# A change to a kernel

A Trainium2 kernel in raw Bass. Each change is traced through the code before it is run; then its result is given, and at the end why.

## The inputs

From the reference program:

~~~python
D_MODEL = 1024
BATCH = 1
SEQ = 2048
DEPTH = 1
DEC_BATCH = 8
DEC_SEQ = 1
PAST_LEN = 16384
PAGE_SIZE = 128
D_POOL = D_MODEL // 2
N_POOL_GROUPS = 4
POOL_GROUP_DIM = D_POOL // N_POOL_GROUPS
POOL_WINDOWS = (2, 4, 8, 16)
POOL_BUF = max(POOL_WINDOWS) - 1
D_SGU = D_MODEL // 2
SGU_HEADS = 4
SGU_HEAD_DIM = D_SGU // SGU_HEADS
CHUNK = 128
D_MIX = D_POOL + D_SGU
D_IN = D_POOL + 2 * D_SGU
N_GROUPS = 4
EXPERTS_PER_GROUP = 8
N_EXPERTS = N_GROUPS * EXPERTS_PER_GROUP
TOP_K_INNER = 2
D_EXPERT = 512
DISPATCH_BLOCK = 128
DEEPNORM_ALPHA = (2.0 * DEPTH) ** 0.25
DEEPNORM_BETA = (8.0 * DEPTH) ** -0.25
LN_EPS = 1e-5
kernel_name = "hymba_pool_sgu_hmoe_deepnorm_adaln_step"
_drawn_inputs = setup_inputs
def setup_inputs(seed: int = 0) -> dict:
    key = jax.random.key(seed)
    ks = jax.random.split(key, 32)
    nrm = lambda k, s, sc: jax.random.normal(k, s, jnp.float32) * sc
    Dm = D_MODEL
    return {
        "x_prompt": nrm(ks[0], (BATCH, SEQ, Dm), 1.0),
        "x_sample": nrm(ks[1], (DEC_BATCH, DEC_SEQ, Dm), 1.0),
        "state_pool": nrm(ks[2], (DEPTH, DEC_BATCH, POOL_BUF, D_POOL), 1.0),
        "c_prompt": nrm(ks[3], (BATCH, Dm), 1.0),
        "c_sample": nrm(ks[4], (DEC_BATCH, Dm), 1.0),
        "w_ada": nrm(ks[5], (DEPTH, Dm, 6 * Dm), 0.1 * Dm ** -0.5),
        "b_ada": nrm(ks[6], (DEPTH, 6 * Dm), 0.01),
        "w_in": nrm(ks[7], (DEPTH, Dm, D_IN), Dm ** -0.5),
        "pool_w": nrm(ks[8], (DEPTH, N_POOL_GROUPS, POOL_GROUP_DIM, POOL_GROUP_DIM), POOL_GROUP_DIM ** -0.5),
        "pool_scale": 1.0 + nrm(ks[9], (DEPTH, D_POOL), 0.1),
        "sgu_norm_g": 1.0 + nrm(ks[10], (DEPTH, D_SGU), 0.1),
        "sgu_w": nrm(ks[11], (DEPTH, SGU_HEADS, CHUNK, CHUNK), CHUNK ** -0.5),
        "sgu_b": 1.0 + nrm(ks[12], (DEPTH, SGU_HEADS, CHUNK), 0.1),
        "w_out": nrm(ks[13], (DEPTH, D_MIX, Dm), DEEPNORM_BETA * D_MIX ** -0.5),
        "ln1_g": 1.0 + nrm(ks[14], (DEPTH, Dm), 0.05),
        "ln1_b": nrm(ks[15], (DEPTH, Dm), 0.02),
        "router_g_w": nrm(ks[16], (DEPTH, Dm, N_GROUPS), Dm ** -0.5),
        "router_g_b": nrm(ks[17], (DEPTH, N_GROUPS), 0.01),
        "router_e_w": nrm(ks[18], (DEPTH, Dm, N_EXPERTS), Dm ** -0.5),
        "router_e_b": nrm(ks[19], (DEPTH, N_EXPERTS), 0.01),
        "exp_w_gate": nrm(ks[20], (DEPTH, N_EXPERTS, Dm, D_EXPERT), Dm ** -0.5),
        "exp_w_up": nrm(ks[21], (DEPTH, N_EXPERTS, Dm, D_EXPERT), Dm ** -0.5),
        "exp_w_down": nrm(ks[22], (DEPTH, N_EXPERTS, D_EXPERT, Dm), DEEPNORM_BETA * D_EXPERT ** -0.5),
        "ln2_g": 1.0 + nrm(ks[23], (DEPTH, Dm), 0.05),
        "ln2_b": nrm(ks[24], (DEPTH, Dm), 0.02),
    }
def setup_inputs(seed=0):
    import zlib
    import numpy as np
    out = dict(_drawn_inputs(seed))
    spreads = {}
    factors = {'b_ada': 3.41, 'router_g_b': 24.829, 'router_e_b': 6.404, 'ln2_b': 2.847}
    for name, (base, spread) in spreads.items():
        noise = np.random.default_rng([zlib.crc32(name.encode()), seed]).standard_normal(out[name].shape)
        drawn = base * np.exp(spread * noise) if base else spread * noise
        out[name] = __import__('jax').numpy.asarray(drawn.astype(out[name].dtype))
    for name, factor in factors.items():
        out[name] = (out[name] * factor).astype(out[name].dtype)
    return out
~~~

## The kernel

This version passes the check below. Parts that the changes do not touch are left out, as marked.

~~~python
import concourse.bass as bass
from concourse import mybir
from contextlib import ExitStack
ALU = mybir.AluOpType
# ... lines 5 to 10 stand in the diff
ds = bass.ds
P = 128
BANK = 512
WINDOWS = (2, 4, 8, 16)
LN_EPS = 1e-5
ALPHA = 2.0 ** 0.25
BIG = 1.0e30
class Region:
    def __init__(self, nc, start, end):
        self.nc, self.at, self.end = nc, start, end
    def take(self, name, shape, dtype):
        n = mybir.dt.size(dtype)
        for s in shape[1:]:
            n *= s
        t = self.nc.alloc_sbuf_tensor_at(name, shape, dtype, offset=self.at)
        self.at += (n + 31) // 32 * 32
        assert self.at <= self.end, (name, self.at - self.end)
        return t
class Chain:
    def __init__(self, eng, sem):
        self.eng, self.sem, self.n = eng, sem, 0
# ... lines 32 to 34 left out
    def wait(self):
        self.eng.wait_ge(self.sem, self.n)
# ... lines 37 to 39 left out
    def restart(self):
        if self.n:
            self.wait()
            self.eng.sem_clear(self.sem)
            self.n = 0
def hybrid_trunk(nc, x_prompt, x_sample, state_pool, c_prompt, c_sample, w_ada, b_ada, w_in, pool_w, pool_scale,
# ... lines 46 to 48 left out
    SEQ, D = x_prompt.shape[1:]
    NS = x_sample.shape[0]
    NT = SEQ // P
    KD = D // P
    DP = state_pool.shape[3]
    BUF = state_pool.shape[2]
    NG = pool_w.shape[1]
    NH = sgu_w.shape[1]
    NRG = router_g_w.shape[2]
    NE = router_e_w.shape[2]
    EPG = NE // NRG
    FE = exp_w_gate.shape[3]
    KF = FE // P
    NC = NS + 1
    NA = 3
    NR = NRG + NE
    NTT = NT + 1
    MAXB = (2 * (SEQ + NS) - NE) // P + NE + 1
    PAIRS = (MAXB + 2) // 2
    NB = 2 * PAIRS + 2
    assert D == 8 * P and DP == BANK and FE == BANK and NG == NH == 4 and NT % 2 == 0 and NB <= P
# ... lines 70 to 72 left out
    gate_v = exp_w_gate[0].rearrange("e (k p) n -> e p k n", p=P)
    up_v = exp_w_up[0].rearrange("e (k p) n -> e p k n", p=P)
    down_v = exp_w_down[0].rearrange("e (k p) n -> e p k n", p=P)
# ... lines 76 to 80 left out
    with ctx:
        def sem(name):
            return ctx.enter_context(nc.semaphore(name))
        def psum(name, cols=BANK):
            return ctx.enter_context(nc.psum_tensor(name, [P, cols], F32))
        base = (nc.sbuf_base + 127) // 128 * 128
        last = Region(nc, base, base + 21504)
        MIX0 = last.end
        W0 = MIX0 + (NT * 8 * P + 8 * NS) * 4
        W1 = W0 + 3 * KD * FE * 4
        W2 = W1 + 3 * KD * FE * 4
        END = nc.sbuf_usable_end
        ident = last.take("ident", [P, P], F32)
        ones = last.take("ones", [P, P], BF16)
        before = last.take("before", [P, P], BF16)
        iota = last.take("iota", [P, P], F32)
        iota_i = last.take("iota_i", [P, P], I32)
        pcol = last.take("pcol", [P, 1], F32)
        eps = last.take("eps", [P, 1], F32)
        cT = last.take("cT", [P, KD, NC], F32)
        cT_k = last.take("cT_k", [P, NC], F32)
        acc = last.take("acc", [P, NA, BANK], F32)
        rw = last.take("rw", [P, KD, NR], F32)
        rb = last.take("rb", [P, NR], F32)
        picked = last.take("picked", [P, NTT, 2, NE], F32)
        rank = last.take("rank", [P, NTT, 2], F32)
        tops = last.take("tops", [P, NTT, 3, 8], F32)
        top = last.take("top", [P, 3, 8], F32)
        seen = last.take("seen", [P, NE], F32)
        seen_b = last.take("seen_b", [P, NE], BF16)
        wt = last.take("wt", [P, NTT, 2], F32)
        dest_i = last.take("dest_i", [P, NTT, 2], I32)
        cum_f = last.take("cum_f", [P, NE], F32)
        cum_i = last.take("cum_i", [1, NE], I32)
        blk_e = last.take("blk_e", [1, NB], I32)
        tok_i = last.take("tok_i", [P, NB], I32)
        mixT = nc.alloc_sbuf_tensor_at("mixT", [P, NT, KD, P], F32, offset=MIX0)
        mixT_s = nc.alloc_sbuf_tensor_at("mixT_s", [P, KD, NS], F32, offset=MIX0 + NT * 8 * P * 4)
        ada0 = nc.alloc_sbuf_tensor_at("ada0", [P, KD, 4 * BANK], F32, offset=MIX0)
        w_in_sb = nc.alloc_sbuf_tensor_at("w_in_sb", [P, KD, 3 * BANK], F32, offset=W0)
        r = Region(nc, W1, W2)
        x_t = [r.take(f"x_t{i}", [P, D], F32) for i in range(2)]
        h_t = r.take("h_t", [P, D], F32)
        hT = [r.take(f"hT{i}", [P, KD, P], F32) for i in range(2)]
# ... lines 125 to 144 left out
        r = Region(nc, W2, END)
        ada_st = [r.take(f"ada_st{i}", [P, 4 * BANK], F32) for i in range(2)]
# ... lines 147 to 149 left out
        r = Region(nc, W1, W2)
        wst_raw = nc.alloc_sbuf_tensor_at("wst_raw", [P, NH, P], F32, offset=W1)
        c_raw = nc.alloc_sbuf_tensor_at("c_raw", [NC, D], F32, offset=W1 + 4096)
# ... lines 153 to 155 left out
        for g in range(NG):
            hist[g] = nc.alloc_sbuf_tensor_at(f"hist{g}", [NS, hist_len[g], P], F32, offset=at)
            at += hist_len[g] * P * 4
        w_out_sb = nc.alloc_sbuf_tensor_at("w_out_sb", [P, KD, D], F32, offset=W0 + KD * FE * 4)
        r = Region(nc, W1, W2)
# ... lines 161 to 169 left out
        h2T = r.take("h2T", [P, KD, P], F32)
        small = Region(nc, W2, END)
        mix_cur = [small.take(f"mix_cur{i}", [P, KD, P], F32) for i in range(2)]
# ... lines 173 to 176 left out
        lgT = small.take("lgT", [P, P], F32)
        el = small.take("el", [P, NE], F32)
        gidx = small.take("gidx", [P, 8], U32)
        gidf = small.take("gidf", [P, 1], F32)
        gm = small.take("gm", [P, NRG], F32)
        eidx = small.take("eidx", [P, 8], U32)
# ... lines 183 to 189 stand in the diff
        nblk = r.take("nblk", [P, NE], F32)
        first = r.take("first", [P, NE], F32)
        zero = r.take("zero", [P, NE], F32)
        dest = r.take("dest", [P, NTT * 2], F32)
        lo_i = r.take("lo_i", [P, NTT * 2], I32)
        hi_i = r.take("hi_i", [P, NTT * 2], I32)
# ... lines 196 to 198 left out
        oh_hi = r.take("oh_hi", [P, NTT * 2, 2, NB], BF16)
        tile_f = r.take("tile_f", [P, NTT * 2], F32)
        cmp = r.take("cmp", [1, NB, NE], F32)
        blk_f = r.take("blk_f", [1, NB], F32)
        ex = r.take("ex", [P, NTT], F32)
        tok_a = r.take("tok_a", [P, 2, NB], F32)
# ... lines 205 to 217 stand in the diff
        ya = [r.take(f"ya{i}", [P, D], F32) for i in range(2)]
        yb = [r.take(f"yb{i}", [P, D], F32) for i in range(2)]
        xf = [r.take(f"xf{i}", [P, D], F32) for i in range(2)]
        fo = [r.take(f"fo{i}", [P, D], F32) for i in range(2)]
        f_a = r.take("f_a", [P, D], F32)
        f_b = [r.take(f"f_b{i}", [P, D], F32) for i in range(2)]
# ... lines 224 to 232 left out
        ps2 = [ctx.enter_context(nc.psum_tensor(f"ps2_{i}", [P, 2 * BANK], F32)) for i in range(4)]
        bank = [ps2[i // 2][:, (i % 2) * BANK:(i % 2 + 1) * BANK] for i in range(8)]
# ... lines 235 to 242 left out
        s_ada0 = [sem(f"ada0_loaded{k}") for k in range(KD)]
# ... lines 244 to 255 left out
        with nc.Block() as block:
            @block.sync
            def _(sp):
                sp.dma_start(c_raw[0:NS, :], c_sample).then_inc(s_c, 16)
                sp.dma_start(c_raw[NS:NC, :], c_prompt).then_inc(s_c, 16)
                for k in range(KD):
# ... lines 262 to 264 left out
                for j in range(4):
                    sp.dma_start(mod_d[:, j * BANK:(j + 1) * BANK], acc[32 * j:32 * j + NC, 0, :]).then_inc(s_mods, 16)
                sp.wait_ge(s_mods, 64)
            @block.scalar
            def _(act):
                act.dma_start(wst_raw[:, :, :], sgu_w[0].rearrange("h t s -> t h s")).then_inc(s_ws, 16)
                for g in range(NA):
                    for j in range(4):
                        at = (4 * g + j) * BANK
                        act.dma_start(acc[32 * j:32 * j + NC, g, :],
                                      row(b_ada[0, at:at + BANK], NC)).then_inc(s_small, 16)
# ... lines 276 to 292 left out
                nc.scalar.copy(cT[:, :, :], bank[0][:, 0:KD * NC].rearrange("p (k c) -> p k c", c=NC)).then_inc(s_cT, 1)
                act.wait_ge(s_wsp, 1)
                nc.scalar.copy(wsT[:, :, :], bank[1].rearrange("p (h s) -> p h s", s=P)).then_inc(s_wsT, 1)
            @block.gpsimd
            def _(pool):
# ... lines 298 to 301 left out
                for g, w in enumerate(WINDOWS):
                    ch.add(nc.gpsimd.memset(band[:, g, :], 1.0))
                    ch.add(nc.gpsimd.memset(bandp[:, g, :], 1.0 / w))
                ch.add(nc.gpsimd.iota(iota_i[:, :], pattern=[[1, P]], base=0, channel_multiplier=0))
# ... lines 306 to 315 left out
                ch.add(nc.gpsimd.affine_select(out=ident[:, :], in_=ident[:, :], compare_op=ALU.not_equal, fill=1.0,
                                               base=0, pattern=[[-1, P]], channel_multiplier=1))
                ch.add(nc.gpsimd.affine_select(out=before[:, :], in_=before[:, :], compare_op=ALU.is_gt, fill=0.0,
                                               base=0, pattern=[[1, P]], channel_multiplier=-1))
                for g, w in enumerate(WINDOWS):
                    ch.add(nc.gpsimd.affine_select(out=bandp[:, g, :], in_=bandp[:, g, :], compare_op=ALU.is_ge,
                                                   fill=0.0, base=w - 1 - P, pattern=[[-1, P]], channel_multiplier=1))
                    ch.link(nc.gpsimd.affine_select(out=band[:, g, :], in_=band[:, g, :], compare_op=ALU.is_ge,
                                                    fill=0.0, base=0, pattern=[[1, P]], channel_multiplier=-1))
                    ch.add(nc.gpsimd.affine_select(out=band[:, g, :], in_=band[:, g, :], compare_op=ALU.is_ge,
                                                   fill=0.0, base=w - 1, pattern=[[-1, P]], channel_multiplier=1))
                ch.wait()
                pool.sem_inc(s_const, 1)
                pool.wait_ge(s_wsT, 1)
                nc.gpsimd.affine_select(out=wsT[:, :, :], in_=wsT[:, :, :], compare_op=ALU.is_ge, fill=0.0,
                                        base=0, pattern=[[0, NH], [1, P]], channel_multiplier=-1).then_inc(s_const, 1)
# ... lines 332 to 334 left out
            def _(dve):
# ... lines 336 to 338 left out
                for g, w in enumerate(WINDOWS):
# ... lines 340 to 342 left out
                    ch.add(nc.vector.tensor_tensor(band0[:, g, :], band0[:, g, :], ident[:, :], ALU.subtract))
                    ch.add(nc.vector.scalar_tensor_tensor(band[:, g, :], band[:, g, :], 1.0 / w, ident[:, :],
                                                          ALU.mult, ALU.subtract))
# ... lines 346 to 351 left out
                dve.sem_inc(s_modr, 1)
# ... lines 353 to 406 left out
        with nc.Block() as block:
            @block.gpsimd
            def _(pool):
                with pool.Fori(0, (NB - NE) // 2) as i:
                    pool.dma_start(ye_d[ds((i * 2 + NE) * P, P), :], zrow[:, :]).then_inc(s_zf, 16)
                    pool.dma_start(ye_d[ds((i * 2 + NE + 1) * P, P), :], zrow[:, :]).then_inc(s_zf, 16)
# ... lines 413 to 415 left out
            def _(sp):
# ... lines 417 to 422 left out
                with sp.Fori(0, NT // 2 - 1) as i:
                    for b in range(2):
                        sp.wait_ge(s_h, i * 2 + b + 1)
                        sp.dma_start(x_t[b][:, :], xp[ds((i * 2 + b + 2) * P, P), :]).then_inc(s_x[b], 16)
                        sp.wait_ge(s_ad, i * 2 + b + 1)
                        sp.dma_start(ada_st[b][:, :], w_ada_v[ds(i + 1, 1), 1 + b].rearrange("a p n -> p (a n)")).then_inc(s_adal[b], 16)
# ... lines 429 to 444 left out
                for g in range(1, NA):
                    for j in range(4):
                        at = (4 * g + j) * BANK
                        sp.dma_start(mod_d[:, at:at + BANK], acc[32 * j:32 * j + NC, g, :]).then_inc(s_mods, 16)
# ... lines 449 to 452 left out
            def _(pe):
# ... lines 454 to 505 left out
                def tile(t, b, i):
                    pe.wait_ge(s_hT, t + 1)
                    lead = isinstance(t, int) and t == 0
# ... lines 509 to 560 left out
            def _(dve):
# ... lines 562 to 575 left out
                def gate(t):
# ... lines 577 to 585 left out
                    dve.sem_inc(s_g, 1)
                def add_unit(t, b):
# ... lines 588 to 592 left out
                    dve.sem_inc(s_aa, 1)
# ... lines 594 to 596 left out
                def head_norm(t, rows=P):
# ... lines 598 to 607 left out
                    dve.sem_inc(s_var, 1)
# ... lines 609 to 616 left out
                def tile(t, b, i):
                    lead = isinstance(t, int) and t == 0
# ... lines 619 to 655 left out
                for g, w in enumerate(WINDOWS):
                    q = slice(g * P, (g + 1) * P)
                    ch.add(nc.vector.scalar_tensor_tensor(g_sb[0:NS, q], g_sb[0:NS, q], 1.0 / w, p_s[0:NS, q],
                                                          ALU.mult, ALU.subtract))
                ch.wait()
                dve.sem_inc(s_hs, 1)
# ... lines 662 to 667 left out
                for h in range(NH):
                    q = slice(h * P, (h + 1) * P)
# ... lines 670 to 673 left out
                dve.sem_inc(s_smu, 1)
                ch.restart()
            @block.scalar
            def _(act):
                ch = Chain(act, s_cha)
                def save_p(t, b, rows=P):
# ... lines 680 to 682 left out
                    nc.scalar.copy(p_sb[b][0:rows, :], bank[2][0:rows, :]).then_inc(s_p, 1)
                def save_u(t, rows=P):
# ... lines 685 to 687 left out
                    nc.scalar.copy(u_sb[0:rows, :], bank[3][0:rows, :]).then_inc(s_u, 1)
                def save_a(t, n=P):
                    act.wait_ge(s_am, t + 1)
                    for g in range(NG):
                        if isinstance(t, int) and t == NT:
                            out = mixT_s[:, g, :]
                        else:
                            out = mixT[:, ds(t, 1), g, :].rearrange("p a c -> p (a c)")
                        ch.add(nc.scalar.activation(out, bank[7][:, g * n:(g + 1) * n], ACT.Copy, scale=psc[:, g:g + 1]))
                    ch.wait()
                    act.sem_inc(s_a, 1)
                def save_gT(t):
                    act.wait_ge(s_gTp, t + 1)
                    nc.scalar.copy(mixT[:, ds(t, 1), NG:NG + NH, :].rearrange("p a h c -> p (a h) c"),
                                   bank[5].rearrange("p (h c) -> p h c", h=NH)).then_inc(s_gT, 1)
                def save_hT(t, b, rows=P):
# ... lines 704 to 706 left out
                    nc.scalar.copy(hT[b][:, :, 0:rows],
                                   ps2[0][:, :].rearrange("p (k t) -> p k t", k=KD)[:, :, 0:rows]).then_inc(s_hT, 1)
# ... lines 709 to 711 left out
                def tile(t, b):
                    lead = isinstance(t, int) and t == 0
                    save_p(t, b)
                    save_u(t)
                    if not lead:
# ... lines 717 to 725 left out
                with act.Fori(1, NT // 2 - 1) as i:
# ... lines 727 to 738 left out
                nc.scalar.copy(mixT_s[:, NG:NG + NH, :],
# ... lines 740 to 759 left out
        s_lg = sem("logits_in_psum")
        s_lr = sem("logits_read")
        s_m = sem("mask_ready")
        s_rk = sem("rank_in_psum")
        s_rkr = sem("rank_read")
# ... lines 765 to 771 stand in the diff
                sp.dma_start(w_out_sb[:, :, :], w_out_v).then_inc(s_wo, 16)
                for t in range(2):
                    sp.dma_start(x_r[t][:, :], xp[t * P:(t + 1) * P, :]).then_inc(s_xr[t], 16)
                for dst, j in ((g1, 2), (sh2, 3), (sc2, 4)):
# ... lines 776 to 782 stand in the diff
                    sp.wait_ge(s_h2, t + 1)
                    sp.dma_start(h2_d[ds(t * P, P), :], h2[b][:, :]).then_inc(s_h2s[b], 16)
                with sp.Fori(0, NT // 2 - 1) as i:
                    for b in range(2):
                        t = i * 2 + b
                        sp.wait_ge(s_xu, t + 1)
                        sp.dma_start(x_r[b][:, :], xp[ds((t + 2) * P, P), :]).then_inc(s_xr[b], 16)
# ... lines 790 to 804 left out
            def _(pe):
                def project(t, b, half, rows=P):
                    if half == 0 and not (isinstance(t, int) and t < 2):
                        pe.wait_ge(s_mixr, t - 1)
                    for k in range(KD):
# ... lines 810 to 813 left out
                        ins = nc.tensor.matmul(ps2[b][0:rows, half * BANK:(half + 1) * BANK], m,
                                               w_out_sb[:, k, half * BANK:(half + 1) * BANK],
                                               start=(k == 0), stop=(k == KD - 1))
                    if half == 1:
                        ins.then_inc(s_mix, 1)
                def h2_transposes(t, b, rows=P):
# ... lines 820 to 822 left out
                    for k in range(KD):
                        ins = nc.tensor.transpose(ps2[2][:, k * P:k * P + rows], h2[b][0:rows, k * P:(k + 1) * P],
                                                  ident[0:rows, 0:rows])
                    ins.then_inc(s_h2p, 1)
                def router(t, rows=P):
# ... lines 828 to 830 left out
                    for k in range(KD):
                        ins = nc.tensor.matmul(bank[6][0:NR, 0:rows], rw[:, k, :], h2T[:, k, 0:rows],
                                               start=(k == 0), stop=(k == KD - 1))
# ... lines 834 to 839 left out
                def ranks(t, rows=P):
                    pe.wait_ge(s_m, t + 1)
                    q = bank[7][0:rows, P:P + NE]
# ... lines 843 to 866 left out
                with pe.Fori(1, NT // 2) as i:
# ... lines 868 to 873 left out
            def _(pool):
                def place(t, b):
                    if not (isinstance(t, int) and t < 2):
                        pool.wait_ge(s_mix, t - 1)
                    nc.gpsimd.tensor_copy(mix_cur[b][:, :, :],
                                          mixT[:, ds(t, 1), :, :].rearrange("p a k c -> p (a k) c")).then_inc(s_mc, 1)
# ... lines 880 to 882 left out
                with pool.Fori(1, NT // 2) as i:
# ... lines 884 to 886 left out
            def _(dve):
                ch = Chain(dve, s_chv)
                def norm(t, b, rows=P):
                    q = slice(0, rows)
                    dve.wait_ge(s_xr[b], (t - b) * 8 + 16)
                    dve.wait_ge(s_mix, t + 1)
                    ins = nc.vector.tensor_tensor(t_r[q, :], ps2[b][q, :], g1[q, :], ALU.mult)
                    ch.link(ins)
                    dve.sem_inc(s_mixr, 1)
                    ch.link(nc.vector.scalar_tensor_tensor(t_r[q, :], x_r[b][q, :], ALPHA, t_r[q, :], ALU.mult, ALU.add))
                    dve.sem_inc(s_xu, 1)
                    for n in range(2):
                        ch.add(nc.vector.bn_stats(bst[q, n, :], t_r[q, n * BANK:(n + 1) * BANK]))
# ... lines 900 to 903 left out
                    ch.link(nc.vector.tensor_scalar(t_r[q, :], t_r[q, :], mv[q, 0:1], inv[q, 0:1], ALU.subtract, ALU.mult))
# ... lines 905 to 914 left out
                def route(t, rows=P):
# ... lines 916 to 943 left out
                    dve.sem_inc(s_rkr, 1)
# ... lines 945 to 972 left out
            def _(act):
                def save_h2T(t, rows=P):
# ... lines 975 to 977 left out
                    nc.scalar.copy(h2T[:, :, 0:rows],
                                   ps2[2][:, :].rearrange("p (k t) -> p k t", k=KD)[:, :, 0:rows]).then_inc(s_h2T, 1)
# ... lines 980 to 982 left out
                def save_lgT(t, rows=P):
# ... lines 984 to 986 left out
                    nc.scalar.copy(lgT[0:NR, 0:rows], bank[6][0:NR, 0:rows]).then_inc(s_lgT, 1)
# ... lines 988 to 997 left out
                with act.Fori(1, NT // 2) as i:
# ... lines 999 to 1010 left out
        with nc.Block() as block:
            @block.tensor
            def _(pe):
                nc.tensor.matmul(bank[0][:, 0:NE], ones[:, :], seen_b[:, :], start=True, stop=True).then_inc(s_cnt, 1)
# ... lines 1015 to 1020 left out
            def _(pool):
                ch = Chain(pool, s_chp)
                ch.link(nc.gpsimd.iota(lo_i[:, :], pattern=[[1, NTT], [0, 2]], base=0, channel_multiplier=0))
                ch.link(nc.gpsimd.tensor_copy(tile_f[:, :], lo_i[:, :]))
                ch.link(nc.gpsimd.iota(cnt_i[:, 0:1], pattern=[[1, 1]], base=0, channel_multiplier=1))
                ch.link(nc.gpsimd.tensor_copy(pcol[:, :], cnt_i[:, 0:1]))
                ch.restart()
                pool.sem_inc(s_inval, 1)
            @block.vector
            def _(dve):
# ... lines 1031 to 1034 left out
                ch.link(V.tensor_scalar(cnt[:, :], bank[0][:, 0:NE], float(P - 1), float(P), ALU.add, ALU.max))
# ... lines 1036 to 1040 left out
                ch.link(V.tensor_tensor(first[:, :], cum_f[:, :], nblk[:, :], ALU.subtract))
                ch.link(V.tensor_scalar(first[:, :], first[:, :], float(P), None, ALU.mult))
                pf = picked[:, :, :, :].rearrange("p t n e -> p (t n) e")
                po = pos[:, :, :, :].rearrange("p t n e -> p (t n) e")
                ch.link(V.tensor_tensor(po, pf, first[:, :].unsqueeze(1).to_broadcast([P, M, NE]), ALU.mult))
# ... lines 1046 to 1065 left out
                dve.sem_inc(s_oh, 1)
                ch.link(V.tensor_tensor(cmp[:, :, :], cum_f[0:1, :].unsqueeze(1).to_broadcast([1, NB, NE]),
                                        iota[0:1, 0:NB].unsqueeze(2).to_broadcast([1, NB, NE]), ALU.is_le))
                ch.link(V.tensor_reduce(blk_f[:, :], cmp[:, :, :], AX_X, ALU.add))
                ch.link(V.tensor_scalar(blk_f[:, :], blk_f[:, :], float(NE - 1), None, ALU.min))
                ch.link(V.tensor_copy(blk_e[:, :], blk_f[:, :]))
                ch.link(V.tensor_copy(cum_i[:, :], cum_f[0:1, :]))
# ... lines 1073 to 1076 left out
                dve.sem_inc(s_tab, 1)
                ch.add(V.tensor_tensor(gd[:, :, :], tops[:, :, 0, :], tops[:, :, 1, 0:1].to_broadcast([P, NTT, 8]), ALU.subtract))
                ch.add(V.tensor_tensor(ex[:, :], tops[:, :, 2, 1], tops[:, :, 2, 0], ALU.subtract))
                ch.wait()
                dve.sem_inc(s_exi, 1)
# ... lines 1082 to 1086 left out
                ch.link(V.tensor_tensor(wt[:, :, 1], wt[:, :, 0], ex[:, :], ALU.mult))
                ch.restart()
            @block.scalar
            def _(act):
                act.wait_ge(s_exi, 1)
                nc.scalar.activation(gd[:, :, :], gd[:, :, :], ACT.Exp).then_inc(s_exo, 1)
# ... lines 1093 to 1115 stand in the diff
            step(1, 1)
            with eng.Fori(1, PAIRS) as i:
# ... lines 1118 to 1176 stand in the diff
                x_transposes(0, 0)
# ... lines 1178 to 1217 stand in the diff
                ch = Chain(pool, s_chp)
                def gather(s, b):
                    if not (isinstance(s, int) and s < 2):
                        pool.wait_ge(s_xTp, s - 1)
                        pool.wait_ge(s_xg[b], (s - b) * 8)
                    ch.link(nc.gpsimd.tensor_copy(idx[b][:, :], tok_i[:, ds(s, 1)]))
                    nc.gpsimd.indirect_dma_start(out=xg[b][:, :], out_offset=None, in_=h2_d[:, :],
# ... lines 1225 to 1231 stand in the diff
                gather(0, 0)
                gather(1, 1)
                pairs(pool, step)
                blocks = pool.value_load(cum_i[0:1, NE - 1:NE], min_val=NE, max_val=MAXB)
                more = pool.snap(blocks // 2)
                pool.wait_ge(s_ys[0], more * 16 + 16)
                pool.wait_ge(s_ys[1], more * 16)
# ... lines 1239 to 1252 left out
        with nc.Block() as block:
            @block.sync
            def _(sp):
# ... lines 1256 to 1260 left out
                with sp.Fori(0, NT // 2 - 1) as i:
                    for b in range(2):
                        t = i * 2 + b
                        sp.wait_ge(s_f1, t + 1)
                        sp.dma_start(xf[b][:, :], x1_d[ds((t + 2) * P, P), :]).then_inc(s_xl[b], 16)
                        sp.wait_ge(s_fo, t + 1)
                        sp.dma_start(y_prompt[0, ds(t * P, P), :], fo[b][:, :]).then_inc(s_fs[b], 16)
# ... lines 1268 to 1279 left out
            def _(pool):
                ch = Chain(pool, s_chp)
                def gathers(t, b, rows=P):
                    if not (isinstance(t, int) and t < 2):
                        pool.wait_ge(s_f1, t - 1)
                    ch.link(nc.gpsimd.tensor_copy(idy[b][0:rows, :], dest_i[0:rows, ds(t, 1), :].rearrange("p a n -> p (a n)")))
                    for n, y in enumerate((ya, yb)):
# ... lines 1287 to 1291 left out
                with pool.Fori(1, NT // 2) as i:
# ... lines 1293 to 1296 left out
            def _(dve):
                ch = Chain(dve, s_chv)
                def tile(t, b, rows=P):
                    q = slice(0, rows)
                    w = [wt[q, ds(t, 1), n:n + 1].rearrange("p a n -> p (a n)") for n in range(2)]
# ... lines 1302 to 1309 left out
                    dve.sem_inc(s_f1, 1)
                    for n in range(2):
                        ch.add(nc.vector.bn_stats(bs2[q, n, :], f_b[b][q, n * BANK:(n + 1) * BANK]))
# ... lines 1313 to 1316 left out
                    ch.link(nc.vector.tensor_scalar(f_b[b][q, :], f_b[b][q, :], mv2[b][q, 0:1], iv2[q, 0:1], ALU.subtract, ALU.mult))
                    ch.link(nc.vector.tensor_tensor(f_b[b][q, :], f_b[b][q, :], lg2[q, :], ALU.mult))
                    dve.sem_inc(s_x2, 1)
# ... lines 1320 to 1322 left out
                    dve.sem_inc(s_fo, 1)
# ... lines 1324 to 1328 left out
                with dve.Fori(1, NT // 2) as i:
# ... lines 1330 to 1335 left out
            def _(act):
# ... lines 1337 to 1341 left out
                with act.Fori(1, NT // 2) as i:
# ... lines 1343 to 1360 left out
    for i, shape in enumerate(_OUTS):
# ... lines 1362 to 1365 left out
~~~

## The check

Each version is built for the chip and then run in the instruction-level simulator with its race detector on. The run must end, and the outputs must be finite and agree with the reference within bounds. A version can fail by a data race, a semaphore race, a deadlock, NaN or inf, wrong values, a read of memory that it has not written, or a refusal by the build. The simulator fills memory that was never written with NaN and refuses most reads of bytes that still belong to an earlier tile.

## Change 1, to the kernel above

~~~diff
--- before.py
+++ after.py
@@ -5,6 +5,7 @@
 ACT = mybir.ActivationFunctionType
 AX_X = mybir.AxisListType.X
 F32 = mybir.dt.float32
+F32R = mybir.dt.float32r
 BF16 = mybir.dt.bfloat16
 I32 = mybir.dt.int32
 U32 = mybir.dt.uint32
@@ -183,7 +184,12 @@
         eidf = small.take("eidf", [P, 2], F32)
         m_b = small.take("m_b", [P, NE], BF16)
         rk = small.take("rk", [P, 2, NE], F32)
-        r = Region(nc, MIX0, W0)
+        UNIT = 2 * FE
+        GU, DN = KD, KF
+        NU = GU + DN
+        LOW_UNITS = 6
+        BLK_END = W0 - LOW_UNITS * UNIT * 4
+        r = Region(nc, MIX0, BLK_END)
         pos = r.take("pos", [P, NTT, 2, NE], F32)
         cnt = r.take("cnt", [P, NE], F32)
         cnt_i = r.take("cnt_i", [P, NE], I32)
@@ -205,13 +211,19 @@
         gd = r.take("gd", [P, NTT, 8], F32)
         gsum = r.take("gsum", [P, NTT], F32)
         den = r.take("den", [P, NTT], F32)
-        wexp = nc.alloc_sbuf_tensor_at("wexp", [P, 2, 3, KD * FE], F32, offset=W0)
-        r = Region(nc, MIX0, W0)
+        wraw = nc.alloc_sbuf_tensor_at("wraw", [P, NU, UNIT], F32, offset=W0)
+        lows = Region(nc, BLK_END, W0)
+        highs = Region(nc, W0 + NU * UNIT * 4, END)
+        halves = [(lows if n < LOW_UNITS else highs).take(f"w_half{n}", [P, UNIT], F32R) for n in range(2 * NU)]
+        w_hi, w_lo = halves[0::2], halves[1::2]
+        r = Region(nc, MIX0, BLK_END)
         xg = [r.take(f"xg{i}", [P, D], F32) for i in range(2)]
-        xT = [r.take(f"xT{i}", [P, KD, P], F32) for i in range(2)]
+        xT_hi = [r.take(f"xT_hi{i}", [P, KD, P], F32R) for i in range(2)]
+        xT_lo = [r.take(f"xT_lo{i}", [P, KD, P], F32R) for i in range(2)]
         sgate = r.take("sgate", [P, FE], F32)
         act_t = r.take("act_t", [P, FE], F32)
-        actT = r.take("actT", [P, KF, P], F32)
+        actT_hi = r.take("actT_hi", [P, KF, P], F32R)
+        actT_lo = r.take("actT_lo", [P, KF, P], F32R)
         y_sb = [r.take(f"y_sb{i}", [P, D], F32) for i in range(2)]
         idx = [r.take(f"idx{i}", [P, 1], I32) for i in range(2)]
         r = Region(nc, W0, END)
@@ -765,7 +777,20 @@
         s_bcs = sem("sample_norm_rows_loaded")
         s_lz = sem("logitsT_zeroed")
         s_mc = sem("mix_placed")
-        s_wl = [sem(f"expert_loaded{i}") for i in range(2)]
+        s_raw = [sem(f"raw_units_loaded{i}") for i in range(NU // 2)]
+        def load_units(eng, e, pair):
+            k = 2 * pair
+            if k < GU:
+                for half, w_v in enumerate((gate_v, up_v)):
+                    eng.dma_start(wraw[:, k:k + 2, half * FE:(half + 1) * FE],
+                                  w_v[ds(e, 1), :, k:k + 2, :].rearrange("a p k n -> p (a k) n")).then_inc(s_raw[pair], 16)
+            else:
+                k -= GU
+                eng.dma_start(wraw[:, GU + k:GU + k + 2, :],
+                              down_v[ds(e, 1), :, k:k + 2, :].rearrange("a p k n -> p (a k) n")).then_inc(s_raw[pair], 16)
+        def raw_count(pair, e):
+            return e * 32 + 32 if 2 * pair < GU else e * 16 + 16
+        EARLY = 2
         with nc.Block() as block:
             @block.sync
             def _(sp):
@@ -776,7 +801,8 @@
                     sp.dma_start(dst[:, :], mod_row(j)).then_inc(s_bc, 16)
                 sp.dma_start(lg1[:, :], row(ln1_g[0])).then_inc(s_bc, 16)
                 sp.dma_start(lb1[:, :], row(ln1_b[0])).then_inc(s_bc, 16)
-                sp.dma_start(wexp[:, 0, 0, :].rearrange("p (k n) -> p k n", k=KD), gate_v[0]).then_inc(s_wl[0], 16)
+                for pair in range(EARLY):
+                    load_units(sp, 0, pair)
                 def store(t, b):
                     sp.wait_ge(s_x1, t + 1)
                     sp.dma_start(x1_d[ds(t * P, P), :], x1[:, :]).then_inc(s_x1s, 16)
@@ -1093,23 +1119,27 @@
                 nc.scalar.activation(ex[:, :], ex[:, :], ACT.Exp).then_inc(s_exo, 1)
             @block.sync
             def _(sp):
-                sp.dma_start(wexp[:, 0, 1, :].rearrange("p (k n) -> p k n", k=KD), up_v[0]).then_inc(s_wl[0], 16)
-                sp.dma_start(wexp[:, 0, 2, :].rearrange("p (k n) -> p k n", k=KF), down_v[0]).then_inc(s_wl[0], 16)
-                for m, w_v in enumerate((gate_v, up_v, down_v)):
-                    sp.dma_start(wexp[:, 1, m, :].rearrange("p (k n) -> p k n", k=w_v.shape[2]), w_v[1]).then_inc(s_wl[1], 16)
-        s_wr = sem("expert_weights_ready")
+                for pair in range(EARLY, NU // 2):
+                    load_units(sp, 0, pair)
+        s_hi = [sem("gate_up_hi_ready"), sem("down_hi_ready")]
+        s_lo = [sem("gate_up_lo_ready"), sem("down_lo_ready")]
+        s_gu = sem("gate_up_units_passed")
+        s_dn = sem("down_units_passed")
         s_xg = [sem(f"rows_gathered{i}") for i in range(2)]
         s_xTp = sem("xT_in_psum")
+        s_xh = sem("xT_hi_ready")
         s_xT = sem("xT_ready")
-        s_gp = sem("gate_in_psum")
-        s_upp = sem("up_in_psum")
         s_sg = sem("silu_ready")
         s_act = sem("act_ready")
         s_aTp = sem("actT_in_psum")
+        s_ah = sem("actT_hi_ready")
         s_aT = sem("actT_ready")
-        s_yp = sem("y_in_psum")
         s_y = sem("y_saved")
         s_ys = [sem(f"y_stored{i}") for i in range(2)]
+        def halves_count(j, e):
+            return (0, e * GU + j + 1) if j < GU else (1, e * DN + j - GU + 1)
+        def is0(s):
+            return isinstance(s, int) and s == 0
         def pairs(eng, step):
             blocks = eng.value_load(cum_i[0:1, NE - 1:NE], min_val=NE, max_val=MAXB)
             step(0, 0)
@@ -1118,59 +1148,70 @@
                 with eng.If(i * 2 < blocks + 1):
                     for b in range(2):
                         step(i * 2 + b, b)
+        def expert_of(eng, s):
+            return eng.value_load(blk_e[0:1, ds(s, 1)], min_val=0, max_val=NE - 1)
+        def refills(eng, split, s, e, gate_up):
+            if gate_up:
+                nxt = expert_of(eng, s + 1)
+                with eng.If(e < nxt):
+                    for j in range(GU):
+                        eng.wait_ge(s_gu, s * GU + j + 1)
+                        split(j, nxt)
+            else:
+                prev = expert_of(eng, s - 1)
+                with eng.If(prev < e):
+                    for j in range(DN):
+                        eng.wait_ge(s_dn, (s - 1) * DN + j + 1)
+                        split(GU + j, e)
         with nc.Block() as block:
             @block.sync
             def _(sp):
-                for b in range(2):
-                    sp.wait_ge(s_wl[b], 48)
-                    sp.sem_inc(s_wr, 1)
-                with sp.Fori(1, NE // 2) as i:
-                    for b in range(2):
-                        done = sp.value_load(cum_i[0:1, ds(i * 2 + b - 2, 1)], min_val=1, max_val=MAXB)
-                        sp.wait_ge(s_yp, done)
-                        for m, w_v in enumerate((gate_v, up_v, down_v)):
-                            sp.dma_start(wexp[:, b, m, :].rearrange("p (k n) -> p k n", k=w_v.shape[2]),
-                                         w_v[ds(i * 2 + b, 1)].rearrange("a p k n -> p (a k) n")).then_inc(s_wl[b], 16)
-                        sp.wait_ge(s_wl[b], i * 48 + 48)
-                        sp.sem_inc(s_wr, 1)
+                with sp.Fori(1, NE) as e:
+                    for pair in range(NU // 2):
+                        kind, count = halves_count(2 * pair + 1, e - 1)
+                        sp.wait_ge(s_lo[kind], count)
+                        load_units(sp, e, pair)
             @block.tensor
             def _(pe):
                 def x_transposes(s, b):
                     pe.wait_ge(s_xg[b], (s - b) * 8 + 16)
-                    if not (isinstance(s, int) and s == 0):
+                    if not is0(s):
                         pe.wait_ge(s_xT, s)
                     for k in range(KD):
                         ins = nc.tensor.transpose(ps2[0][:, k * P:(k + 1) * P], xg[b][:, k * P:(k + 1) * P], ident[:, :])
                     ins.then_inc(s_xTp, 1)
-                def product(out, xs, n, base, k_tiles, cols, half):
-                    for k in range(k_tiles):
-                        ins = nc.tensor.matmul(out, xs[:, k, :], wflat[:, ds(base + (k * cols + half * BANK), BANK)],
-                                               start=(k == 0), stop=(k == k_tiles - 1))
+                def unit(outs, a_hi, a_lo, u, first, last):
+                    for n in range(2):
+                        q = slice(n * BANK, (n + 1) * BANK)
+                        nc.tensor.matmul(outs[n], a_hi, w_hi[u][:, q], start=first, stop=False)
+                    for n in range(2):
+                        q = slice(n * BANK, (n + 1) * BANK)
+                        nc.tensor.matmul(outs[n], a_hi, w_lo[u][:, q], start=False, stop=False)
+                    for n in range(2):
+                        q = slice(n * BANK, (n + 1) * BANK)
+                        ins = nc.tensor.matmul(outs[n], a_lo, w_hi[u][:, q], start=False, stop=last)
                     return ins
-                wflat = wexp[:, :, :, :].rearrange("p b m n -> p (b m n)")
-                W = KD * FE
                 def step(s, b):
-                    lead = isinstance(s, int) and s == 0
-                    e = pe.value_load(blk_e[0:1, ds(s, 1)], min_val=0, max_val=NE - 1)
-                    pe.wait_ge(s_wr, e + 1)
+                    e = expert_of(pe, s)
                     pe.wait_ge(s_xT, s + 1)
-                    base = pe.snap((e % 2) * (3 * W))
-                    if not lead:
+                    if not is0(s):
                         pe.wait_ge(s_sg, s)
-                    product(bank[2], xT[b], 1, base, KD, FE, 0).then_inc(s_gp, 1)
-                    if not lead:
                         pe.wait_ge(s_act, s)
-                    product(bank[3], xT[b], 1, base + W, KD, FE, 0).then_inc(s_upp, 1)
-                    if not lead:
-                        ep = pe.value_load(blk_e[0:1, ds(s - 1, 1)], min_val=0, max_val=NE - 1)
-                        basep = pe.snap((ep % 2) * (3 * W))
+                    for k in range(GU):
+                        pe.wait_ge(s_lo[0], e * GU + k + 1)
+                        unit((bank[2], bank[3]), xT_hi[b][:, k, :], xT_lo[b][:, k, :], k, k == 0, k == GU - 1).then_inc(s_gu, 1)
+                    x_transposes(s + 1, 1 - b)
+                    if not is0(s):
+                        prev = expert_of(pe, s - 1)
                         pe.wait_ge(s_aT, s)
                         if not (isinstance(s, int) and s == 1):
                             pe.wait_ge(s_y, s - 1)
-                        product(ps2[2][:, 0:BANK], actT, 1, basep + 2 * W, KF, D, 0)
-                        product(ps2[2][:, BANK:2 * BANK], actT, 1, basep + 2 * W, KF, D, 1).then_inc(s_yp, 1)
-                    x_transposes(s + 1, 1 - b)
+                        for k in range(DN):
+                            pe.wait_ge(s_lo[1], prev * DN + k + 1)
+                            unit((bank[4], bank[5]), actT_hi[:, k, :], actT_lo[:, k, :], GU + k, k == 0, k == DN - 1).then_inc(s_dn, 1)
                     pe.wait_ge(s_act, s + 1)
+                    if not is0(s):
+                        pe.wait_ge(s_aT, s)
                     for k in range(KF):
                         ins = nc.tensor.transpose(bank[6][:, k * P:(k + 1) * P], act_t[:, k * P:(k + 1) * P], ident[:, :])
                     ins.then_inc(s_aTp, 1)
@@ -1178,40 +1219,64 @@
                 pairs(pe, step)
             @block.scalar
             def _(act):
+                def split_hi(j, e):
+                    act.wait_ge(s_raw[j // 2], raw_count(j // 2, e))
+                    nc.scalar.copy(w_hi[j][:, :], wraw[:, j, :]).then_inc(s_hi[j >= GU], 1)
                 def save_xT(s, b):
                     act.wait_ge(s_xTp, s + 1)
                     if not (isinstance(s, int) and s < 2):
-                        act.wait_ge(s_upp, s - 1)
-                    nc.scalar.copy(xT[b][:, :, :], ps2[0][:, :].rearrange("p (k t) -> p k t", k=KD)).then_inc(s_xT, 1)
+                        act.wait_ge(s_gu, (s - 1) * GU)
+                    nc.scalar.copy(xT_hi[b][:, :, :], ps2[0][:, :].rearrange("p (k t) -> p k t", k=KD)).then_inc(s_xh, 1)
                 def step(s, b):
-                    lead = isinstance(s, int) and s == 0
-                    act.wait_ge(s_gp, s + 1)
-                    if not lead:
+                    e = expert_of(act, s)
+                    refills(act, split_hi, s, e, True)
+                    act.wait_ge(s_gu, s * GU + GU)
+                    if not is0(s):
                         act.wait_ge(s_act, s)
                     nc.scalar.activation(sgate[:, :], bank[2], ACT.Silu).then_inc(s_sg, 1)
-                    if not lead:
-                        act.wait_ge(s_yp, s)
+                    save_xT(s + 1, 1 - b)
+                    if not is0(s):
+                        refills(act, split_hi, s, e, False)
+                        act.wait_ge(s_dn, s * DN)
                         if not (isinstance(s, int) and s < 3):
-                            act.wait_ge(s_ys[1 - b], stored(s - 1, 1 - b))
+                            act.wait_ge(s_ys[1 - b], (s - 1 - (1 - b)) * 8)
                         nc.scalar.copy(y_sb[1 - b][:, :], ps2[2][:, :]).then_inc(s_y, 1)
-                    save_xT(s + 1, 1 - b)
-                def stored(s, b):
-                    return (s - b) * 8
+                    act.wait_ge(s_aTp, s + 1)
+                    nc.scalar.copy(actT_hi[:, :, :], bank[6].rearrange("p (k t) -> p k t", k=KF)).then_inc(s_ah, 1)
                 save_xT(0, 0)
+                for j in range(NU):
+                    split_hi(j, 0)
                 pairs(act, step)
             @block.vector
             def _(dve):
+                def split_lo(j, e):
+                    kind, count = halves_count(j, e)
+                    dve.wait_ge(s_hi[kind], count)
+                    nc.vector.tensor_tensor(w_lo[j][:, :], wraw[:, j, :], w_hi[j][:, :].bitcast(F32), ALU.subtract).then_inc(s_lo[kind], 1)
+                def save_xT(s, b):
+                    dve.wait_ge(s_xh, s + 1)
+                    if not (isinstance(s, int) and s < 2):
+                        dve.wait_ge(s_gu, (s - 1) * GU)
+                    nc.vector.tensor_tensor(xT_lo[b][:, :, :], ps2[0][:, :].rearrange("p (k t) -> p k t", k=KD),
+                                            xT_hi[b][:, :, :].bitcast(F32), ALU.subtract).then_inc(s_xT, 1)
                 def step(s, b):
-                    lead = isinstance(s, int) and s == 0
+                    e = expert_of(dve, s)
+                    refills(dve, split_lo, s, e, True)
                     dve.wait_ge(s_sg, s + 1)
-                    dve.wait_ge(s_upp, s + 1)
-                    if not lead:
+                    dve.wait_ge(s_gu, s * GU + GU)
+                    if not is0(s):
                         dve.wait_ge(s_aTp, s)
                     nc.vector.tensor_tensor(act_t[:, :], sgate[:, :], bank[3], ALU.mult).then_inc(s_act, 1)
-                    dve.wait_ge(s_aTp, s + 1)
-                    if not lead:
-                        dve.wait_ge(s_yp, s)
-                    nc.vector.tensor_copy(actT[:, :, :], bank[6].rearrange("p (k t) -> p k t", k=KF)).then_inc(s_aT, 1)
+                    save_xT(s + 1, 1 - b)
+                    if not is0(s):
+                        refills(dve, split_lo, s, e, False)
+                        dve.wait_ge(s_dn, s * DN)
+                    dve.wait_ge(s_ah, s + 1)
+                    nc.vector.tensor_tensor(actT_lo[:, :, :], bank[6].rearrange("p (k t) -> p k t", k=KF),
+                                            actT_hi[:, :, :].bitcast(F32), ALU.subtract).then_inc(s_aT, 1)
+                save_xT(0, 0)
+                for j in range(NU):
+                    split_lo(j, 0)
                 pairs(dve, step)
             @block.gpsimd
             def _(pool):
@@ -1225,7 +1290,7 @@
                                                  in_offset=bass.IndirectOffsetOnAxis(ap=idx[b][:, 0:1], axis=0)).then_inc(s_xg[b], 16)
                 def step(s, b):
                     gather(s + 2, b)
-                    if not (isinstance(s, int) and s == 0):
+                    if not is0(s):
                         pool.wait_ge(s_y, s)
                         pool.dma_start(ye_d[ds((s - 1) * P, P), :], y_sb[1 - b][:, :]).then_inc(s_ys[1 - b], 16)
                     ch.restart()
~~~

### Trace

1. The diff, in order.
 - `F32R` is added as a dtype name.
 - The counting region now ends at `BLK_END = W0 - 6*1024*4`.
 - `wexp` becomes `wraw` (12 units of [P, 1024]), plus 24 F32R halves `w_hi`/`w_lo` in `lows` and `highs`. `xT` and `actT` become hi/lo pairs.
 - `s_wl` becomes six `s_raw` semaphores, with `load_units`, `raw_count` and `EARLY = 2`.
 - The early gate load of block 3 becomes pairs 0 and 1. The counting block loads pairs 2 to 5.
 - `s_hi`, `s_lo`, `s_gu`, `s_dn`, `s_xh`, `s_ah` are new. `s_wr`, `s_gp`, `s_upp`, `s_yp` go.
 - SP, PE, ACT and DVE get new programs on banks 0-6. Pool changes only its `is0` test.

2. Constants: NT=16, KD=8, KF=4, NE=32. MAXB = 4080//128 + 33 = 64, PAIRS=33, NB=68, GU=8, DN=4, NU=12.

3. Space in the expert region. MIX0 to W0 is 65792 bytes, less 24576 leaves 41216. `xg`, `xT_hi`, `xT_lo` and `y_sb` take 4*8192 = 32768. `sgate`, `act_t`, `actT_hi`, `actT_lo` take 8192. `idx` takes 64. The sum is 41024, so 192 bytes remain.

4. Space in the counting region. `pos` 4352; five [P,NE] buffers 640; `dest`, `lo_i`, `hi_i` 480; `oh_hi` 34*2*68*2 = 9248; `tile_f` 160; `cmp` 8704; `blk_f` 288; `ex` 96; `tok_a` 544; `gd` 544; `gsum` and `den` 192. That is 25248, leaving 15968 for the left-out lines 196 to 198. A BF16 one-hot of 34*128 would take 8704. The hidden lines cannot be summed exactly.

5. Space high up. `lows` holds 6*4096 = 24576 exactly. `highs` begins at W0+49152 = W1 and takes 18*4096 = 73728, so it ends at base + 21504 + 65792 + 49152 + 73728 = base + 210176. The Trainium skill puts usable SBUF at about 208 KiB, so about 2,600 bytes are left beyond these 210176, if base is where the usable space begins. `nc.sbuf_base` is not printed; this stays a small open risk.

6. Do the loads or halves hit live data? Units 0-3 are 16384 bytes from W0, ending exactly where `w_out_sb` starts (`offset=W0 + KD * FE * 4`). `w_in_sb` is older, and the removed gate load wrote the same bytes in the same block. Units 4-11 overlay `w_out_sb` only in the counting block, after block 3. The halves beyond W2 overlay `small`, whose visible users (`mix_cur`, `lgT`, `el`) are in block 3. `blk_e`, `cum_i`, `tok_i` and `ident` are in `last`. Closed for the printed names.

7. Load shapes. `w_v[ds(e,1), :, k:k+2, :]` becomes "p (a k) n" = [128,2,512], and the destination slice is [128,2,512]. Does the merge of `a` with a partial `k` fail? `save_gT` merges `ds(t,1)` with 4 of 8 rows the same way, where the size-1 stride does not match either; that form builds. For down, [128,2,1024] matches `UNIT`.

8. Raw counts. Pairs 0-3 get two DMAs per expert, 32; pairs 4-5 get one, 16. `raw_count` gives e*32+32 and e*16+16, both full totals. SP loads expert e only after `s_lo[kind]` for unit 2*pair+1 of e-1. Pair 0, e=1: `s_lo[0]` >= 2; pair 5, e=1: kind 1, count 4; pair 3, e=31: 248. DVE posts `s_lo` after its wait on `s_hi`, so ACT's read of `wraw` is covered too. No increment of a later round can fill an earlier wait.

9. Can an expert be skipped, breaking the counts? `cnt` is `ALU.add` P-1 then `ALU.max` P, so each expert has at least one block and `blk_e` rises by 0 or 1. Padding blocks clip to 31. The largest step is 65; it reads `blk_e[66]` and gathers column 67, within 68.

10. Gate/up refills. In step s, if e < nxt, ACT and DVE both wait `s_gu >= s*8+j+1`, the increment of PE's last matmul of unit j in step s. The Trainium skill says matmuls complete in program order, so all six reads of that unit are over. PE then waits `s_lo[0] >= e*8+k+1`. For expert 1 at k=0 that is 9, the first refill increment. DVE's older read of `w_hi` precedes `s_lo`, which PE waited on before `s_gu`, so ACT's overwrite is ordered.

11. Down refills. Step s passes the down units of block s-1, bringing `s_dn` from (s-1)*4 to s*4. The refill waits for (s-1)*4+j+1, exactly that unit. Step 1: 1 to 4. Step 2's product uses expert(1) and waits `s_lo[1] >= prev*4+k+1`; for prev=1 that is 5 to 8, supplied in step 1. Closed.

12. Deadlock through SP's in-order program? Take one-block experts, step s with expert e. ACT's gate refill needs raw pairs 0-3 of e+1. SP must first issue pairs 4 and 5 of e, which need `s_lo[1]` for e-1, made by step s-1 at the latest (initially for expert 0). Then pair 0 of e+1 needs `s_lo[0]` of e, also made already. SP next stops at pair 4 of e+1 until down e is split later in step s, and pairs 0-3 are out by then. No cycle.

13. Cycle among the compute engines? PE step s: gate/up needs `s_sg>=s`, `s_act>=s`, `s_xT>=s+1`, all from step s-1. Then x transposes(s+1) need `s_xT>=s+1` and a gather from pool step s-1. ACT then silus and saves `xT_hi`; DVE multiplies on `s_aTp>=s` and saves `xT_lo`. PE's down product needs `s_aT>=s` and `s_y>=s-1`, both older. PE then waits `s_act>=s+1`, which DVE posts before its down refill. Acyclic. At start, `save_xT(0,0)` precedes the splits on both engines and PE issues `x_transposes(0,0)` first.

14. PSUM. Banks 0-1: ACT reads, posts `s_xh`, then DVE reads and posts `s_xT`; PE rewrites after `s_xT`. Bank 6: ACT, `s_ah`, DVE, `s_aT`, and PE waits `s_aT>=s` before the new transposes. Banks 2 and 3 are guarded by `s_sg` and `s_act`, banks 4-5 by `s_y`. ACT and DVE never meet in one bank.

15. SBUF reuse. `xT_hi[b]` and `xT_lo[b]` for s wait `s_gu >= (s-1)*8`, the end of step s-2, their last user. `actT_hi` and `actT_lo` for s follow `s_dn >= s*4`, the end of the product of s-1. `act_t` waits `s_aTp>=s`; `sgate` waits `s_act>=s`. `y_sb[1-b]` waits (s-1-(1-b))*8: at s=3 that is 16, the first store of that slot. Pool's final waits count the same stores.

16. Arithmetic and operands. `start` is set only on the first hi*hi matmul of each bank at k=0; bank 2 and bank 3 are separate zero regions. hi*hi + hi*lo + lo*hi omits only lo*lo. Outputs are 512 columns, one bank. Both matmul operands are F32R, written as F32R by ACT or DVE; DVE reads hi through `.bitcast(F32)` of equal size. Each DVE instruction has at most one PSUM tensor. The Trainium skill lists no F32R operand rule that these break.

17. Weighing. No ordering or count fault appears. What stays open is whether the regions fit above the base, the hidden counting buffers, and the builder's treatment of F32R and register use. The riskiest new access is ACT overwriting `w_hi[j]` while PE or DVE may still read it; `eng.wait_ge(s_gu, s * GU + j + 1)`, behind PE's wait on `s_lo`, closes it. The forecast is a pass.

Verdict before the run: it passes the check (chance of passing: 80 in 100).

### Result

The version passed the check.

## Why change 1 passed

A near version failed with a data race:

~~~text
RaceCondition: Single-core race (core 0)
READ(wraw_163) without proper synchronization with prior op WRITE(wraw_163) that updates raw_units_loaded4 to 48, but this READ only waited on raw_units_loaded4 >= 32. The prior op is SDMA packets on HWDGE queue of SP (qSPDynamicHW) engines 0,1,2,3,4,5,6,7,8,9,10,11,12,13,14,15 (#156 on engine 0).
[cut]
~~~

From that version to this one (the hunks that bear on the fault; 2 others are left out):

~~~diff
--- before.py
+++ after.py
@@ -1122,6 +1122,6 @@
                 for pair in range(EARLY, NU // 2):
                     load_units(sp, 0, pair)
-        s_hi = sem("unit_hi_ready")
-        s_lo = sem("unit_lo_ready")
+        s_hi = [sem("gate_up_hi_ready"), sem("down_hi_ready")]
+        s_lo = [sem("gate_up_lo_ready"), sem("down_lo_ready")]
         s_gu = sem("gate_up_units_passed")
         s_dn = sem("down_units_passed")
@@ -1137,4 +1137,6 @@
         s_y = sem("y_saved")
         s_ys = [sem(f"y_stored{i}") for i in range(2)]
+        def halves_count(j, e):
+            return (0, e * GU + j + 1) if j < GU else (1, e * DN + j - GU + 1)
         def is0(s):
             return isinstance(s, int) and s == 0
@@ -1167,5 +1169,6 @@
                 with sp.Fori(1, NE) as e:
                     for pair in range(NU // 2):
-                        sp.wait_ge(s_lo, e * NU - NU + 2 * pair + 2)
+                        kind, count = halves_count(2 * pair + 1, e - 1)
+                        sp.wait_ge(s_lo[kind], count)
                         load_units(sp, e, pair)
             @block.tensor
@@ -1219,5 +1222,5 @@
                 def split_hi(j, e):
                     act.wait_ge(s_raw[j // 2], raw_count(j // 2, e))
-                    nc.scalar.copy(w_hi[j][:, :], wraw[:, j, :]).then_inc(s_hi, 1)
+                    nc.scalar.copy(w_hi[j][:, :], wraw[:, j, :]).then_inc(s_hi[j >= GU], 1)
                 def save_xT(s, b):
                     act.wait_ge(s_xTp, s + 1)
@@ -1248,6 +1251,7 @@
             def _(dve):
                 def split_lo(j, e):
-                    dve.wait_ge(s_hi, e * NU + j + 1)
-                    nc.vector.tensor_tensor(w_lo[j][:, :], wraw[:, j, :], w_hi[j][:, :].bitcast(F32), ALU.subtract).then_inc(s_lo, 1)
+                    kind, count = halves_count(j, e)
+                    dve.wait_ge(s_hi[kind], count)
+                    nc.vector.tensor_tensor(w_lo[j][:, :], wraw[:, j, :], w_hi[j][:, :].bitcast(F32), ALU.subtract).then_inc(s_lo[kind], 1)
                 def save_xT(s, b):
                     dve.wait_ge(s_xh, s + 1)
~~~

The weakest place is the reload of `wraw` by SP. When one step has both `prev < e` and `e < nxt`, ACT and DVE split gate/up of the next expert before down of the current one. The order of refills is therefore not expert by expert.

With one-block experts 0, 1 and 2, the near version's single `s_lo` goes 12 (expert 0), 20 (gate/up 1), 28 (gate/up 2), and only then 32 (down 1). SP's wait for pair 4 of expert 2 is `e * NU - NU + 2 * pair + 2` = 22. The second gate/up unit of expert 2 meets it, while down units 8 and 9 of expert 1 are unsplit. SP may then rewrite them.

The message fits: the write takes `raw_units_loaded4` to 48, which is expert 2, and the read waited for 32, `raw_count(4, 1)`. ACT's `split_hi` is the likely reader; the message does not name it.

Here `halves_count` gives pair 4 of expert 2 the wait `s_lo[1] >= 6`, and only down splits raise `s_lo[1]`. That count needs unit 9 of expert 1 split by DVE, which itself follows ACT through `s_hi[1]`. The deciding rule is from the code: where other increments can also fill a count, it proves a given increment only if the increments arrive in the counted order.

The trace in hindsight. The forecast was right. Step 8 decided it, with steps 10 and 11: the raw counts and the per-kind `s_lo` counts recompute (2, 4, 248; 9; 5 to 8). The trace never said that gate/up of the next expert is split before down of the current one, so it did not show what the two counters are for; step 12 came closest with "until down e is split later in step s". Steps 4 and 5 left space open on unprinted lines and `nc.sbuf_base`; the pass settles both for this build, and likewise the merged view in step 7 and the builder's acceptance of F32R in step 16. It settles nothing about the chip, which was not run.

To carry over. When refills of two kinds of buffer share one semaphore, write down the order in which the increments are issued for back-to-back one-block experts; if the kinds interleave out of the counted order, the shared count does not show which kind is done, and giving each kind its own count, as here, cures it.
